# A change to a kernel

A Trainium2 kernel in raw Bass. Each change is traced through the code before it is run; then its result is given, and at the end why.

## The inputs

From the reference program:

~~~python
D_MODEL = 1024
BATCH = 1
SEQ = 1024
DEPTH = 2
CHUNK = 64
N_META = 16
N_A_LAYERS = DEPTH // 2
N_B_LAYERS = DEPTH - N_A_LAYERS
GDN_HEADS = 8
GDN_HEAD_DIM = 128
GDN_WIDTH = GDN_HEADS * GDN_HEAD_DIM
CONV_WIDTH = 4
SB_HEADS = 16
SB_HEAD_DIM = 64
SB_WIDTH = SB_HEADS * SB_HEAD_DIM
SB_BLOCK = 128
D_FF = -(-(8 * D_MODEL) // (3 * 256)) * 256
GDN_IN_COLS = 4 * GDN_WIDTH + 2 * GDN_HEADS
EPS = 1e-6
kernel_name = "yoco_gdn_stickbreaking_hybrid"
_drawn_inputs = setup_inputs
def setup_inputs(seed: int = 0) -> dict:
    key = jax.random.key(seed)
    ks = jax.random.split(key, 20)
    f32 = jnp.float32
    dense = lambda k, shape, fan_in: jax.random.normal(k, shape, f32) * (fan_in ** -0.5)
    gain = lambda k, shape: 1.0 + 0.02 * jax.random.normal(k, shape, f32)
    dt = jnp.exp(jax.random.uniform(ks[5], (N_A_LAYERS, GDN_HEADS), f32, math.log(1e-3), math.log(1e-1)))
    return {
        "x": jax.random.normal(ks[0], (BATCH, SEQ, D_MODEL), f32),
        "meta_tokens": jax.random.normal(ks[1], (N_META, D_MODEL), f32),
        "gdn_norm_g": gain(ks[2], (N_A_LAYERS, D_MODEL)),
        "gdn_w_in": dense(ks[3], (N_A_LAYERS, D_MODEL, GDN_IN_COLS), D_MODEL),
        "gdn_conv_w": dense(ks[4], (N_A_LAYERS, CONV_WIDTH, 3 * GDN_WIDTH), CONV_WIDTH),
        "gdn_a_log": jnp.log(jax.random.uniform(ks[6], (N_A_LAYERS, GDN_HEADS), f32, 1.0, 16.0)),
        "gdn_dt_bias": dt + jnp.log(-jnp.expm1(-dt)),
        "gdn_onorm_g": gain(ks[7], (N_A_LAYERS, GDN_HEAD_DIM)),
        "gdn_w_out": dense(ks[8], (N_A_LAYERS, GDN_WIDTH, D_MODEL), GDN_WIDTH),
        "kv_norm_g": gain(ks[9], (D_MODEL,)),
        "w_kv": dense(ks[10], (D_MODEL, 2 * SB_WIDTH), D_MODEL),
        "sb_norm_g": gain(ks[11], (N_B_LAYERS, D_MODEL)),
        "sb_w_q": dense(ks[12], (N_B_LAYERS, D_MODEL, SB_WIDTH), D_MODEL),
        "sb_w_o": dense(ks[13], (N_B_LAYERS, SB_WIDTH, D_MODEL), SB_WIDTH),
        "ffn_norm_g": gain(ks[14], (DEPTH, D_MODEL)),
        "ffn_w_gate_up": dense(ks[15], (DEPTH, D_MODEL, 2 * D_FF), D_MODEL),
        "ffn_w_down": dense(ks[16], (DEPTH, D_FF, D_MODEL), D_FF),
        "final_norm_g": gain(ks[17], (D_MODEL,)),
    }
def setup_inputs(seed=0):
    import zlib
    import numpy as np
    out = dict(_drawn_inputs(seed))
    spreads = {}
    factors = {'gdn_onorm_g': 4.438,
     'kv_norm_g': 5.395,
     'sb_norm_g': 8.0,
     'ffn_norm_g': 3.021,
     'final_norm_g': 2.872}
    for name, (base, spread) in spreads.items():
        noise = np.random.default_rng([zlib.crc32(name.encode()), seed]).standard_normal(out[name].shape)
        drawn = base * np.exp(spread * noise) if base else spread * noise
        out[name] = __import__('jax').numpy.asarray(drawn.astype(out[name].dtype))
    for name, factor in factors.items():
        out[name] = (out[name] * factor).astype(out[name].dtype)
    return out
~~~

## The kernel

This version passes the check below. Parts that the changes do not touch are left out, as marked.

~~~python
import concourse.bass as bass
from concourse import mybir
from contextlib import ExitStack
F32 = mybir.dt.float32
F32R = mybir.dt.float32r
BF16 = mybir.dt.bfloat16
ALU = mybir.AluOpType
ACT = mybir.ActivationFunctionType
D = 1024
KT = D // 128
SEQ = 1024
META = 16
# ... lines 13 to 31 left out
FG = FF // 256
# ... lines 33 to 83 left out
GP = 2 * FG
DOWN_K = [(0, 4), (4, 4), (8, 3)]
NP = GP + 4 * len(DOWN_K)
RING = (4, 5)
STEPS = [(p, i) for i in (0, 2, 6, 1, 3, 4, 5) for p in range(2)] + [(p, i) for p in range(2, GP) for i in range(7)]
for _p in range(GP, NP, 4):
    STEPS += [(p, i) for i in range(5) for p in (_p, _p + 1)] + [(p, i) for p in (_p, _p + 1) for i in (5, 6)]
    STEPS += [(p, i) for p in (_p + 2, _p + 3) for i in range(7)]
STEP_NO = {s: n for n, s in enumerate(STEPS)}
# ... lines 93 to 101 left out
ADDS = [(p, i, w, r) for p, i in STEPS for w, r in adds(p, i)]
READ_FROM = [max([e + 1 for e in range(a) if ADDS[e][0] == v[0] and ADDS[e][2] == v[3]], default=0) for a, v in enumerate(ADDS)]
FIRST_ADD = {s: min([a for a, v in enumerate(ADDS) if v[:2] == s], default=None) for s in STEPS}
READ_OUT = [max([a + 1 for a, v in enumerate(ADDS) if STEP_NO[v[:2]] <= n], default=0) for n in range(len(STEPS))]
COMPLETE = {(p, b): max(a + 1 for a, v in enumerate(ADDS) if v[0] == p and v[2] == b) for p in range(NP) for b in BLOCKS}
COMPLETE_STEP = {(p, b): max(STEP_NO[v[:2]] for v in ADDS if v[0] == p and v[2] == b) for p in range(NP) for b in BLOCKS}
GATE_STEP = {k: 8 if k == (0, (0, 0)) else COMPLETE_STEP[k] for k in COMPLETE_STEP if k[0] < GP and k[0] % 2 == 0}
FINISH_AT = {}
for _p in range(0, GP, 2):
    for _n, _b in enumerate(BLOCKS):
        FINISH_AT.setdefault(GATE_STEP[_p, _b] + 3, []).append((_p, _n))
for _p in [p for p in range(NP) if p % 2 or p >= GP]:
# ... lines 114 to 117 left out
for _p in range(2, NP):
    _n = STEP_NO[_p, 0]
    _turn = (_p - GP) % 4 if _p >= GP else 3
# ... lines 121 to 125 left out
INTO_NO = {s: n for n, s in enumerate([s for n in sorted(FINISH_AT) for s in FINISH_AT[n] if s[0] >= GP])}
TILE_ORDER = [0, 1, 2, 3, 4, 5, 7, 6]
def tiles_of(p):
    return 4 if p < GP else DOWN_K[(p - GP) // 4][1]
def operand_of_step(n):
    p, i = STEPS[n]
    return ((p - GP) // 4, i) if p >= GP and (p - GP) % 4 == 0 else None
def ahead(n, ring):
    new = [n + ring - 1] if ring == 4 else [4, 5] if n == 1 else [n + 4]
    return [w for w in new if w < len(STEPS)]
# ... lines 136 to 139 left out
Y_AT = {len(STEPS) - 5: [0, 1], len(STEPS) - 3: [2, 3], len(STEPS) - 2: [4, 5]}
REFILL_AT = {STEP_NO[GP + 4 * c, 0] + (-2, -1, 1, 2, 4, 5, 7)[i]: (c, i) for c in range(len(DOWN_K)) for i in range(7)}
def trunk(nc, x, meta_tokens, gdn_norm_g, gdn_w_in, gdn_conv_w, gdn_a_log, gdn_dt_bias, gdn_onorm_g,
# ... lines 143 to 163 left out
    with ctx:
# ... lines 165 to 174 left out
        class Mill:
# ... lines 176 to 182 left out
            def weight_block(self, p, i):
# ... lines 184 to 187 left out
                if p < GP:
# ... lines 189 to 196 left out
            def out_block(self, p, b):
                return (self.ua if p % 2 else self.sg)[:, b[0], b[1], :]
# ... lines 199 to 416 left out
            kdx = pair("kdx", [C, HG])
            egl = core("egl", [128, 3, 8])
            Gt = core("Gt", [128, 8, C])
        with ExitStack() as a:
            raw = [a.enter_context(nc.sbuf_tensor(f"raw{s}", [128, D], F32)) for s in range(4)] + raw45
        WL = [keep(f"WL{s}", [128, D], F32R) for s in range(4)] + WL45
        WH = [keep(f"WH{s}", [128, D], F32R) for s in range(4)] + WH45
        raw, WL, WH = raw + kraw, WL + kWL, WH + kWH
        YH = keep("YH", [128, KT, L], F32R)
        YL = keep("YL", [128, KT, L], F32R)
        PS = ctx.enter_context(nc.psum_tensor("PS", [128, 8, 512], F32))
        raw_in = [sem(f"raw_in{s}") for s in range(4)]
        raw_in += [None, None] + raw_in
        w_gain, w_hi, w_lo, mm_chunk, taken = (sem(n) for n in ("w_gain", "w_hi", "w_lo", "mm_chunk", "taken"))
        y_hi, y_lo, sq_r, acc_r, ss_r, ssln, r_r = (sem(n) for n in (
            "y_hi", "y_lo", "sq_r", "acc_r", "ss_r", "ssln", "r_r"))
        c_dt = sem("c_dt")
        x_in = [sem(f"x_in{i}") for i in range(4)]
        p_in, cst, cst2, x_tr, x_cpa, x_cpv, p_cp = (sem(n) for n in (
            "p_in", "cst", "cst2", "x_tr", "x_cpa", "x_cpv", "p_cp"))
        y_lp, x_ss, x_rc, x_dg, x_rb, x_r = (sem(n) for n in ("y_lp", "x_ss", "x_rc", "x_dg", "x_rb", "x_r"))
        ab_in, ab_h, ab_l, ab_mm, ab_cp, sml = (sem(n) for n in (
            "ab_in", "ab_h", "ab_l", "ab_mm", "ab_cp", "sml"))
        conv = sem("conv")
        ob = sem("ob")
        stored = [sem("stored0"), sem("stored1")]
        o_out = [sem(f"o_out{i}") for i in range(4)]
        block = ctx.enter_context(nc.Block())
        SQ0 = {P_GO: 0, P_KV: 24, P_O: 27}
        ACC0 = {P_GO: 0, P_KV: 21, P_O: 30}
        R0 = {P_GO: 0, P_KV: 2, P_O: 5}
        SQ_END, R_END = 43, 7
        Y0 = {"x": 0, P_KV: 9}
        cs = {}
        for n in ("ss kk tr x xu ft ks up op sp oss rn eg dec vt xc mh ml uf oc orn dm kn nt att u kd r us snew on "
                  "sq m0 lt qk sm2").split():
            cs[n] = [sem(f"c_{n}{g}") for g in range(2)]
        dm0, lt0 = sem("dm0"), sem("lt0")
        c_load, c_loadv, c_gb, c_gs, c_gate, c_s0, x_hi, x_lo, x_lp = (sem(n) for n in (
            "c_load", "c_loadv", "c_gb", "c_gs", "c_gate", "c_s0", "x_hi", "x_lo", "x_lp"))
        def by_head(t):
            return t.rearrange("p (h j) -> p h j", h=HG)
        def lower(t, v):
            first, step, count, width = BELOW[v]
            lead = max(0, first + width - step)
            return t[..., lead:lead + step * count].rearrange(("p (m w) -> p m w" if len(t.shape) == 2 else "p h (m w) -> p h m w"),
                                                              w=step)[..., first - lead:first - lead + width]
        def upper(t, v):
            b, count = 2 << v, BELOW[v][2]
            if v == 4:
                return t[..., 0:96].rearrange(("p (m w) -> p m w" if len(t.shape) == 2 else "p h (m w) -> p h m w"), w=32)[..., 0:3:2, :]
            return t[..., 0:2 * b * count].rearrange(("p (m w) -> p m w" if len(t.shape) == 2 else "p h (m w) -> p h m w"),
                                                     w=2 * b)[..., 0:b]
        def split(t, v):
            return t.rearrange(("p (m w) -> p m w" if len(t.shape) == 2 else "p h (m w) -> p h m w"), w=BELOW[v][3])
        def since(ended, n):
            return ended[0], ended[1] + n
        spare = iter([(cs[n][g], NC) for n in "ss kk tr ft ks up op oss us r sq m0 eg vt kn dm nt att kd uf".split() for g in range(2)]
                     + [(cs[n][g], 6 * NC) for n in "x xu xc u lt".split() for g in range(2)]
                     + [(cs[n][g], 2 * NC) for n in "qk rn dec oc orn on".split() for g in range(2)]
                     + [(cs[n][g], NC - 1) for n in "sp sm2 snew".split() for g in range(2)])
        for m in mills:
            (m.f_sum, m.f_hi, m.f_lo, m.f_mm, m.f_t, m.f_d, m.f_s, m.f_g, m.f_r, m.f_a, m.f_x, m.f_h, m.q_a, m.q_b, m.q_c, m.q_lo,
             m.q_t, m.q_p, m.q_g, m.d_hi, m.d_lo, m.st_a, m.st_b, m.st_c, m.st_d) = (next(spare) for _ in range(25))
            m.x_raw = [next(spare) for _ in range(7)]
            m.f_raw = [next(spare) for _ in range(2)]
        def out_free(m, p, b):
            n = BLOCKS.index(b)
            if p < 2:
                return [(ss_r, R0[P_O] + 2)] if m.layer and p == 0 and b[1] else []
            if p <= GP + 1:
                g = p // 2
                if p % 2 == 0:
                    return [since(m.f_a, 4 * (g - 1) + n + 1) if n in (1, 3) else since(m.st_c, 16 * g)]
                return [since({0: m.st_a, 1: m.st_d, 2: m.st_b, 3: m.st_d}[n], 16 * g)]
            return [since(m.f_h, INTO_NO[p - 2, n] + 1)]
        def step_done(p, i):
            return STEP_NO[p, i] + 1
        t_load = [sem("t_load0"), sem("t_load1")]
        (t_vload, t_hi, t_lo, t_zero, t_z, t_kp, t_km, t_p, t_tr, t_ca, t_pv, t_ot, t_oh, t_ol) = (
            sem(f"t_{n}") for n in "vload hi lo zero z kp km p tr ca pv ot oh ol".split())
        PSf = PS[:, :, :].rearrange("p b n -> p (b n)")
        def keys_of(j):
            return (KL0, KH0, QS0) if j == 0 else (set_o if j % 2 else set_e)
        PARTS = [2] * 8 + [1] * 8 + [2] * 8
        def stored_by(l):
            return 16 * (16 + sum(PARTS[l % 2:l + 1:2]))
        def dvT_of(j):
            return dvT1 if j else dvT0
        def dV_of(j):
            return dV12[j % 2] if j else dV0
        def P_of(U):
            return (PB, Psm)[U % 2][U // 2 % 2]
        def PT_of(U):
            return (PTb, PTs)[U % 2][U // 2 % 2]
        def tail_of(U):
            return 512 if U % 2 else 1024
        def q_bank(m, ch):
            return 5 - ch if m % 2 else 6 + ch
        def weights_of(ph, j):
            w = {P_GO: w_go, P_KV: w_kvv, P_Q: w_q, P_O: w_o}[ph]
            return w[:, :, ds(j * 128, 128)]
        def slot3(t):
            return t[:, :].rearrange("p (k n) -> p k n", k=KT)
        TILES = [(0, META, 8)] + [(META + 128 * t, 128, t) for t in range(8)]
        IN_JOBS = [(h, s) for h in range(GH) for s in range(3)] + [(h, 3) for h in range(GH)]
        QKV = 3 * GH
        GO_ORDER = [(0, 0), (1, 0), (0, 1), (1, 1), (2, 0), (2, 1), (3, 0), (3, 1), (0, 2), (1, 2), (2, 2), (3, 2)] + [(l, ch) for l in range(4, 8) for ch in range(3)]
        GO_BANK = [6, 7, 2, 3, 0, 1, 6, 7, 4, 5] + [i % 6 for i in range(8, 10)] + [i % 6 for i in range(12, 24)]
        GO_PREV = [max([v for v in range(i) if GO_BANK[v] == GO_BANK[i]], default=-1) for i in range(24)]
        PLACE = {P_GO: {lc: i for i, lc in enumerate(GO_ORDER)},
                 P_O: {(l, ch): 2 * l + ch for l in range(8) for ch in range(2)}}
        X_GROUP = [0, 0, 1, 1, 2, 2, 2, 3, 3]
        ON_POOL = (2, 4, 6, 8)
        OPENED = {(0, 0): 1, (1, 0): 2, (0, 1): 3, (1, 1): 4, (0, 2): 5, (1, 2): 6}
        Y_NEED = [(3, 1), (4, 3), (5, 4)]
        @block.sync
        def _(sp):
            def in_weight(j):
                h, s = IN_JOBS[j]
                sp.dma_start(slot3(raw[j % 4]), w_in[:, :, h * 128 + s * D:h * 128 + s * D + 128]).then_inc(raw_in[j % 4], 16)
            xv = x[0].rearrange("(t p) n -> p t n", p=128)
            sp.dma_start(xin[0:META, 8, :], meta_tokens).then_inc(x_in[0], 16)
            sp.dma_start(xin[:, 0:1, :], xv[:, 0:1]).then_inc(x_in[0], 16)
            in_weight(0)
            sp.dma_start(xin[:, 1:3, :], xv[:, 1:3]).then_inc(x_in[1], 16)
            sp.wait_ge(x_in[0], 32)
            sp.dma_start(xin[:, 3:6, :], xv[:, 3:6]).then_inc(x_in[2], 16)
            in_weight(1)
            sp.dma_start(xin[:, 6:8, :], xv[:, 6:8]).then_inc(x_in[3], 16)
            in_weight(2)
            in_weight(3)
            sp.dma_start(wab[:, :, 0:16], w_in[:, :, 4 * D:4 * D + 16]).then_inc(ab_in, 16)
            sp.dma_start(alog[:, :], gdn_a_log[0:1, :].broadcast_to([C, 8])).then_inc(c_dt, 16)
            sp.dma_start(dtb[:, :], gdn_dt_bias[0:1, :].broadcast_to([C, 8])).then_inc(c_dt, 16)
            for j in range(4, 4 * GH):
                sp.wait_ge(mm_chunk, OPENED[j - 4, 2] if j < 6 else 3 * (j - 3))
                in_weight(j)
                if j == 12:
                    sp.wait_ge(sml, SMALL)
                    sp.dma_start(s_g.rearrange("c h j -> (c h) j"), gT[:, :]).then_inc(c_gs, 16)
                if j == 30:
                    sp.wait_ge(c_gs, 16)
                    sp.dma_start(gBc[:, :, :], s_g[0:1].broadcast_to([128, 8, C])).then_inc(c_gb, 16)
                    for b in range(2):
                        sp.wait_ge(stored[b], 8 * QKV)
                    sp.dma_start(Xqk[:, :, :], s_in[0, :, 0:16 * C].rearrange("p (t j) -> p t j", j=C)).then_inc(c_load, 16)
                    sp.dma_start(Xv[:, :, :], s_in[0, :, 16 * C:24 * C].rearrange("p (t j) -> p t j", j=C)).then_inc(c_loadv, 16)
# ... lines 565 to 600 left out
            def raw_pair(m, p):
                if p < GP:
# ... lines 603 to 605 left out
                else:
                    c, j = divmod(p - GP, 4)
# ... lines 608 to 614 left out
            def keep_first(m, g):
                sp.wait_ge(*since(m.f_a, 4 * g + 2))
                sp.dma_start(kept(m, g, 0, 2), m.ua[:, :, 0, :]).then_inc(m.st_a[0], 16)
            def keep_rest(m, g):
                sp.wait_ge(*since(m.f_a, 4 * g + 3))
                sp.dma_start(kept(m, g, 2, 1), m.ua[:, 1, 1:2, :]).then_inc(m.st_b[0], 16)
                sp.wait_ge(*since(m.f_x, 4 * g + 2))
                sp.dma_start(kept(m, g, 3, 2), m.sg[:, :, :, :].rearrange("p m h n -> p (m h) n")[:, 0:4:3, :]).then_inc(m.st_c[0], 16)
                sp.wait_ge(*since(m.f_x, 4 * g + 4))
                sp.dma_start(kept(m, g, 5, 2), m.ua[:, :, :, :].rearrange("p m h n -> p (m h) n")[:, 1:3, :]).then_inc(m.st_d[0], 16)
            def refill(m, c, i):
                k0, kn = DOWN_K[c]
                q = X_OF[i]
                sp.wait_ge(*since(m.f_mm, step_done(GP + 4 * c - 1, i)))
                sp.wait_ge(*since({0: m.st_a, 1: m.st_a, 6: m.st_b, 2: m.st_c, 3: m.st_c, 4: m.st_d, 5: m.st_d}[q], 16 * (k0 + kn)))
                sp.dma_start(m.q_full(q, 0, kn), s_a[m.layer][k0:k0 + kn, KEPT[q]].rearrange("g p n -> p g n")).then_inc(m.x_raw[i][0], 16)
            def loads(m):
                for p in range(NP):
                    if p % 2 == 0 and 2 <= p <= GP:
                        keep_rest(m, p // 2 - 1)
                    chunk = (p + 1 - GP) // 4 if p + 1 >= GP and (p + 1 - GP) % 4 == 0 and p + 1 < NP else None
# ... lines 636 to 643 left out
                    if p % 2 and p < GP:
# ... lines 645 to 660 left out
            sp.wait_ge(*since(m.f_mm, len(STEPS)))
# ... lines 662 to 703 left out
            sp.wait_ge(*since(mills[1].f_mm, len(STEPS)))
# ... lines 705 to 713 left out
        def _(pool):
# ... lines 715 to 750 left out
            for i in ON_POOL:
                t0, n, _ = TILES[i]
                pool.wait_ge(y_hi, i + 1)
                pool.tensor_tensor(YL[:, :, t0:t0 + n], hT[:, :, t0:t0 + n], YH[:, :, t0:t0 + n].bitcast(F32),
                                   ALU.subtract).then_inc(y_lp, 1)
# ... lines 756 to 813 left out
            for c in range(-1, NC + 1):
                levels, t, h = 0 <= c < NC, c - 1, c + 1
                tail, head = 0 <= t, h < NC
                if levels:
                    mask(c, 4, 0)
                    decayed(c, 1, 0)
                    mask(c, 1, 1)
                if head and h:
                    squares(h, 0)
                if levels:
                    mask(c, 2, 1)
                    mask(c, 3, 1)
                    decayed(c, 1, 1)
                    mask(c, 5, 0)
                if tail and t < NC - 1:
                    fade(t, 0)
                if levels:
                    mask(c, 4, 1)
                if tail and t < NC - 1:
                    fade(t, 1)
                if head and h:
                    squares(h, 1)
                if head:
                    decayed(h, 0, 0)
                if levels:
                    mask(c, 5, 1)
                    mask(c, 6, 0)
                if head:
                    first_mask(h, 0)
                if levels:
                    mask(c, 6, 1)
                if head:
                    mask(h, 1, 0)
                    first_mask(h, 1)
                    decayed(h, 0, 1)
                    mask(h, 2, 0)
                    mask(h, 3, 0)
                if c == -1:
                    for g in range(2):
                        pool.memset(S[g][:, :], 0.0).then_inc(c_s0, 1)
                        pool.memset(X5[g][0:64, :], 0.0).then_inc(c_s0, 1)
            t0, n = ALL_CH[1]
            for g in range(2):
                pool.wait_ge(x_hi, 3 + g)
                pool.tensor_tensor(XL[:, HG * g:HG * g + HG, t0:t0 + n], onx[:, HG * g:HG * g + HG, t0:t0 + n],
                                   XH[:, HG * g:HG * g + HG, t0:t0 + n].bitcast(F32), ALU.subtract).then_inc(x_lp, 1)
            def mill(m):
                def weight_sum(p, i):
                    a11, a21 = m.weight_block(p, 0), m.weight_block(p, 3)
                    if i == 5:
                        pool.wait_ge(*since(m.f_raw[p % 2], 16 * (p // 2 + 1)))
                        out, a, b, op = m.weight_block(p, 5), a21, m.weight_block(p, 4), ALU.add
                    elif i == 3:
                        pool.wait_ge(*since(m.f_sum, SUM_NO[p, 5] + 1))
                        out, a, b, op = a21, a21, a11, ALU.subtract
                    elif i == 1:
                        pool.wait_ge(*since(m.f_sum, SUM_NO[p, 3] + 1))
                        pool.wait_ge(*since(m.f_lo, step_done(p, 0)))
                        out, a, b, op = a11, m.weight_block(p, 5), a11, ALU.subtract
                    else:
                        pool.wait_ge(*since(m.f_sum, SUM_NO[p, 1] + 1))
                        pool.wait_ge(*since(m.f_lo, step_done(p, 2)))
                        out, a, b, op = m.weight_block(p, 6), m.weight_block(p, 2), a11, ALU.subtract
                    pool.tensor_tensor(out, a, b, op).then_inc(m.f_sum[0], 1)
                def gate_scaled(p, n):
                    g, b = p // 2, BLOCKS[n]
                    pool.wait_ge(*since(m.f_g, 4 * g + n + 1))
                    pool.tensor_tensor(m.out_block(p, b), m.out_block(p, b), m.factor(b[1]), ALU.mult).then_inc(m.f_r[0], 1)
                def activated(p, n):
                    g, b = p // 2, BLOCKS[n]
# ... lines 884 to 889 stand in the diff
                    pool.wait_ge(*since(m.f_d, COMPLETE[p, b]))
                    if c:
                        pool.wait_ge(*since(m.f_h, INTO_NO[p - 4, n] + 1))
                    dst = m.half_stream(2 * j + b[0], b[1])
                    pool.tensor_tensor(dst, dst, m.out_block(p, b), ALU.add).then_inc(m.f_h[0], 1)
                ph = m.before
                for l in range(8):
                    if l:
                        for ch, (t0, n) in enumerate(ph.chunks):
                            pool.wait_ge(sq_r, SQ0[ph] + ph.nch * l + ch + 1)
                            pool.tensor_tensor(m.sums[ch], m.sums[ch], m.square[:, 0:n], ALU.add).then_inc(acc_r, 1)
                    if l < 4:
                        pool.wait_ge(taken, m.ready(l))
                        pool.tensor_tensor(m.q_full(3, l, 1)[:, 0, :], m.half_stream(l, 1), m.half_stream(l, 0), ALU.subtract).then_inc(m.q_p[0], 1)
                    for p, i in {3: [(0, 5), (0, 3)], 4: [(1, 5), (1, 3)], 5: [(0, 1)], 6: [(1, 1)]}.get(l, []):
                        weight_sum(p, i)
                weight_sum(0, 6)
                weight_sum(1, 6)
                pool.wait_ge(*since(m.q_g, 8))
                pool.wait_ge(*since(m.q_t, 4))
                pool.tensor_tensor(m.q_full(2, 0, 4), m.q_full(2, 0, 4), m.q_full(4, 0, 4), ALU.subtract).then_inc(m.q_p[0], 1)
                for n in range(4, len(STEPS) + 4):
                    for p, i in SUM_AT.get(n, []):
                        weight_sum(p, i)
                    for p, b in FINISH_AT.get(n, []):
                        if p >= GP:
# ... lines 916 to 921 stand in the diff
            def store(l):
                m, b, n = l % 8, l % 2, L if l < 16 else SEQ
                pool.wait_ge(t_lo, l + 1)
                if l // 8 != 1:
                    pool.dma_start((s_kh, None, s_qh)[l // 8][m], partH[b][:, 0:n].bitcast(F32)).then_inc(stored[b], 16)
                    pool.dma_start((s_kl, None, s_ql)[l // 8][m], partL[b][:, 0:n].bitcast(F32)).then_inc(stored[b], 16)
                else:
                    pool.dma_start(s_dv[m], partL[b][:, :].bitcast(F32)).then_inc(stored[b], 16)
            def unseen(unit):
                n = z_place(unit)[1]
                last = P_of(unit)[:, n - 128:n]
                pool.wait_ge(t_kp, unit + 1)
                pool.affine_select(out=last, in_=last, compare_op=ALU.is_ge, fill=1.0, base=-1,
                                   pattern=[[-1, 128]], channel_multiplier=1).then_inc(t_km, 1)
            for l in range(23):
                if l == 22:
                    unseen(0)
                    unseen(1)
                store(l)
                if l == 19:
                    pool.memset(dV0[:, 0:8, 64:192], 0.0).then_inc(t_zero, 1)
                    pool.memset(dV0[:, 8, :], 0.0).then_inc(t_zero, 1)
            pool.wait_ge(mm_chunk, P_O.mm0)
            for h in range(2):
                pool.memset(PTb[h][:, 1024:1056], 0.0).then_inc(t_zero, 1)
                pool.memset(PTs[h][:, 512:544], 0.0).then_inc(t_zero, 1)
            unseen(2)
            for unit, d in zip((3, 4), dV12):
                pool.memset(d[:, 0:8, 64:192], 0.0).then_inc(t_zero, 1)
                pool.memset(d[:, 8, :], 0.0).then_inc(t_zero, 1)
                unseen(unit)
            store(23)
            for unit in range(5, PAIRS * NU):
                unseen(unit)
            mill(mills[1])
        @block.scalar
        def _(act):
            def hi(s, count):
                act.wait_ge(raw_in[s], count)
                act.activation(WH[s][:, :], raw[s][:, :], ACT.Copy).then_inc(w_hi, 1)
            def hi_scaled(s, count):
                act.wait_ge(w_gain, count)
                act.activation(WH[s][:, :], raw[s][:, :], ACT.Copy).then_inc(w_hi, 1)
            def rsqrt(dst, sums, i):
                act.wait_ge(ss_r, i + 1)
                act.activation(dst, sums, ACT.Ln, bias=epsc[:, 0:1], scale=1.0 / D).then_inc(ssln, 1)
                act.wait_ge(ssln, i + 1)
                act.activation(dst, dst, ACT.Exp, scale=-0.5).then_inc(r_r, 1)
            act.dma_start(prow[0:96, :], gdn_conv_w[0].rearrange("w (t p) -> (w t) p", p=128)).then_inc(p_in, 16)
            for col, v in ((GN, gdn_norm_g[0]), (KVN, kv_norm_g), (SBN, sb_norm_g[0])):
                act.dma_start(prow[col:col + 8, :], v.rearrange("(t p) -> t p", p=128)).then_inc(p_in, 16)
            act.dma_start(prow[ON:ON + 1, :], gdn_onorm_g).then_inc(p_in, 16)
            act.dma_start(prow2[0:16, :], ffn_norm_g.rearrange("l (t p) -> (l t) p", p=128)).then_inc(p_in, 16)
            act.dma_start(prow2[16:24, :], final_norm_g.rearrange("(t p) -> t p", p=128)).then_inc(p_in, 16)
            act.preload_act_table_set(LOG_EXP)
            act.wait_ge(cst, 10)
            for i, (t0, n, _) in enumerate(TILES):
                act.wait_ge(x_tr, 2 * i + (1 if i < 2 else 3))
                act.activation(hT[:, 0:4, t0:t0 + n], PS[:, 4 + 2 * (i % 2), :].rearrange("p (k n) -> p k n", k=4)[:, :, 0:n],
                               ACT.Copy).then_inc(x_cpa, 1)
                if i == 3:
                    hi_scaled(0, 1)
                act.wait_ge(x_cpa, i + 1)
                act.wait_ge(x_cpv, i + 1)
                act.activation(YH[:, :, t0:t0 + n], hT[:, :, t0:t0 + n], ACT.Copy).then_inc(y_hi, 1)
                if i == 5:
                    hi_scaled(1, 2)
            for i, (t0, n, t) in enumerate(TILES):
                if i:
                    act.wait_ge(x_ss, i)
                act.activation(sqx[0:n, :], xin[0:n, t, :], ACT.Square, accum_out=rcol[0:n, i:i + 1]).then_inc(x_ss, 1)
# ... lines 993 to 1176 left out
            def stream_high(t):
                m, p = mills[0], GP + 8 + t // 2
# ... lines 1179 to 1181 left out
                elif t < 4:
                    act.wait_ge(*since(m.f_lo, len(STEPS)))
                elif t < 6:
                    act.wait_ge(*since(m.f_mm, step_done(NP - 1, 2)))
                else:
                    act.wait_ge(*since(m.f_mm, len(STEPS)))
                act.activation(y_high(t), hT[:, t, :], ACT.Copy).then_inc(y_hi, 1)
            def mill(m):
                ph = m.before
                def block_high(n):
                    p, i = STEPS[n]
# ... lines 1193 to 1200 left out
                def first_sum(p):
# ... lines 1202 to 1204 left out
                    act.activation(m.parts(m.out_block(p, (1, 0))), m.acc(STEP_NO[p, 0]), ACT.Copy).then_inc(m.f_t[0], 1)
                def gated(p, n):
                    act.wait_ge(*since(m.f_s, 4 * (p // 2) + n + 1))
                    act.activation(m.out_block(p, BLOCKS[n]), m.out_block(p, BLOCKS[n]), ACT.Silu).then_inc(m.f_g[0], 1)
# ... lines 1209 to 1250 left out
                for n in range(1, len(STEPS) + 1):
# ... lines 1252 to 1265 left out
                    p, i = STEPS[n - 1]
                    if i == 0:
                        first_sum(p)
                    if n > 1:
                        for p in range(0, GP, 2):
# ... lines 1271 to 1383 left out
        def _(dve):
            def lo(s, count):
                dve.wait_ge(w_hi, count)
                dve.tensor_tensor(WL[s][:, :], raw[s][:, :], WH[s][:, :].bitcast(F32), ALU.subtract).then_inc(w_lo, 1)
# ... lines 1388 to 1391 left out
            def low(i):
                t0, n, _ = TILES[i]
                dve.wait_ge(y_hi, i + 1)
                dve.tensor_tensor(YL[:, :, t0:t0 + n], hT[:, :, t0:t0 + n], YH[:, :, t0:t0 + n].bitcast(F32),
                                  ALU.subtract).then_inc(y_lo, 1)
# ... lines 1397 to 1471 left out
            def first_differences(h, g):
# ... lines 1473 to 1476 left out
                for i in range(HG):
                    y = dve.scalar_tensor_tensor(dec[g][:, i * C:(i + 1) * C], gBc[0:C, HG * g + i, :],
                                                 sm[:, h, HG * g + i:HG * g + i + 1], negm[:, :], ALU.subtract, ALU.add)
# ... lines 1480 to 1531 left out
            def differences(h, g):
                if h:
                    first_differences(h, g)
                dve.tensor_tensor(kdx[g][:, :].unsqueeze(2), gBc[0:C, HG * g:HG * g + HG, C - 1:C],
                                  sm[:, h, HG * g:HG * g + HG].unsqueeze(2), ALU.subtract).then_inc(cs["dm"][g], 1)
# ... lines 1537 to 1583 left out
            def residue(t, g):
# ... lines 1585 to 1588 left out
                dve.tensor_tensor(Ru[g][:, :], V[t % 2][g][:, :], PS[0:C, 4 + g, :], ALU.subtract).then_inc(cs["r"][g], 1)
# ... lines 1590 to 1611 left out
            def low(ch, g):
                t0, n = ALL_CH[ch]
                dve.wait_ge(x_hi, 2 * ch + g + 1)
                dve.tensor_tensor(XL[:, HG * g:HG * g + HG, t0:t0 + n], onx[:, HG * g:HG * g + HG, t0:t0 + n],
                                  XH[:, HG * g:HG * g + HG, t0:t0 + n].bitcast(F32), ALU.subtract).then_inc(x_lo, 1)
# ... lines 1617 to 1656 left out
                if head and h:
                    unit(h, 1)
                if head:
                    scores(h, 0)
                if levels:
                    add_u(c, 3, 0)
                if c == NC - 1:
                    lo(0, P_GO.job0 + 1)
                if head:
                    scores(h, 1)
                if levels:
                    add_u(c, 4, 1)
                    add_u(c, 4, 0)
                if c == NC - 1:
                    lo(1, P_GO.job0 + 2)
                if head:
                    keys(h, 0)
                if levels:
                    residue(c, 0)
                if tail:
                    gated(t, 1)
                if head:
                    first_m(h, 0)
                if levels:
                    add_u(c, 5, 0)
                    add_u(c, 5, 1)
                if head:
                    first_m(h, 1)
            gated(NC - 1, 0)
            low(2, 0)
            low(2, 1)
            def stream_low(t):
                dve.wait_ge(y_hi, Y0[P_KV] + TILE_ORDER.index(t) + 1)
                dve.tensor_tensor(y_low(t), hT[:, t, :], y_high(t).bitcast(F32), ALU.subtract).then_inc(y_lo, 1)
            def mill(m):
                ph = m.before
                def block_low(n):
                    p, i = STEPS[n]
                    kn = tiles_of(p)
                    dve.wait_ge(*since(m.f_hi, n + 1))
                    dve.tensor_tensor(m.RL[n % m.ring][:, 0:kn, :], m.weight_block(p, i), m.RH[n % m.ring][:, 0:kn, :].bitcast(F32),
                                      ALU.subtract).then_inc(m.f_lo[0], 1)
                def gained_low(q, k, t, h, high, count):
                    dve.wait_ge(*since(high, count))
                    dve.scalar_tensor_tensor(m.q_low(q, k, 1)[:, 0, :], m.half_stream(t, h), m.gain_of(t),
                                             m.q_high(q, k, 1)[:, 0, :].bitcast(F32), ALU.mult, ALU.subtract).then_inc(m.q_lo[0], 1)
                def gained_less(q, k, t, h, less):
                    dve.scalar_tensor_tensor(m.q_full(q, k, 1)[:, 0, :], m.half_stream(t, h), m.gain_of(t),
                                             m.q_full(less, k, 1)[:, 0, :], ALU.mult, ALU.subtract).then_inc(m.q_t[0], 1)
                def whole_low(q, high, count):
                    dve.wait_ge(*since(high, count))
                    dve.tensor_tensor(m.q_low(q, 0, 4), m.q_full(q, 0, 4), m.q_high(q, 0, 4).bitcast(F32), ALU.subtract).then_inc(m.q_lo[0], 1)
                def evict(n):
                    p, i = STEPS[n]
                    z = m.acc(n)
                    for j, (w, r) in enumerate(adds(p, i)):
                        a = FIRST_ADD[p, i] + j
                        if j == 0:
                            dve.wait_ge(*since(m.f_mm, n + 1))
                        if READ_FROM[a]:
                            dve.wait_ge(*since(m.f_d, READ_FROM[a]))
                        elif r == (1, 0):
                            dve.wait_ge(*since(m.f_t, p + 1))
                        if not any(ADDS[e][0] == p and ADDS[e][2] == w for e in range(a)):
                            for free in out_free(m, p, w):
                                dve.wait_ge(*free)
                        dve.tensor_tensor(m.parts(m.out_block(p, w)), z, m.parts(m.out_block(p, r)), ALU.add).then_inc(m.f_d[0], 1)
                def scaled(p, n):
                    b = BLOCKS[n]
                    dve.wait_ge(*since(m.f_d, COMPLETE[p, b]))
# ... lines 1727 to 1743 stand in the diff
                    dve.tensor_tensor(m.q_low(X_OF[i], 0, kn), m.q_full(X_OF[i], 0, kn), m.q_high(X_OF[i], 0, kn).bitcast(F32),
                                      ALU.subtract).then_inc(m.d_lo[0], 1)
                def residual(l, ch):
                    t0, n = ph.chunks[ch]
                    place = PLACE[ph][l, ch]
                    dve.wait_ge(mm_chunk, ph.mm0 + place + 1)
                    bank = 2 * (l % 2) + ch if m.layer else GO_BANK[place]
                    dst = hT[:, l, t0:t0 + n]
                    dve.tensor_tensor(dst, PS[:, bank, 0:n], dst, ALU.add).then_inc(taken, 1)
                if m.layer:
                    for s in (2, 3):
                        lo(s, ph.job0 + s + 1)
                else:
                    for l, ch in GO_ORDER[2:10]:
                        residual(l, ch)
                for l in range(8):
                    for ch in range(ph.nch):
                        if m.layer or PLACE[ph][l, ch] >= 10:
                            residual(l, ch)
                    if 0 < l < 5:
                        lo((l - 1) % 4, ph.job0 + l + 4)
                    for k in second_tiles(m, l):
                        dve.wait_ge(taken, m.ready(k + 4))
                        dve.wait_ge(*since(m.q_g, k + 1))
                        gained_less(4, k, k + 4, 1, 3)
                    gained_low(l // 4, l % 4, l, 0, m.q_a, l + 1)
                    if l >= 4:
                        block_low(l - 4)
                for k in range(4):
                    gained_low(6, k, 4 + k, 1, m.q_c, k + 1)
                for n in range(1, len(STEPS) + 1):
                    for w in ahead(n, m.ring):
                        block_low(w)
                    if n == 2:
                        dve.wait_ge(*since(m.q_t, 4))
                        for k in range(4):
                            gained_less(5, k, 4 + k, 0, 4)
                        dve.wait_ge(*since(m.q_p, 5))
                        dve.wait_ge(*since(m.q_t, 8))
                        whole_low(4, m.q_b, 4)
                    evict(n - 1)
                    for p in range(0, GP, 2):
# ... lines 1786 to 1794 stand in the diff
                        whole_low(5, m.q_c, 6)
                    if n == 9:
                        whole_low(3, m.q_c, 7)
                    if n in REFILL_AT:
                        refill_low(*REFILL_AT[n])
                    if m.layer == 0 and n in Y_AT:
                        for t in Y_AT[n]:
                            stream_low(t)
                    if m.layer == 0 and n == len(STEPS) - 1:
                        gain(6, KVN, 16 * (P_KV.slot0[0] + 1))
            def result(t):
                z = PS[:, :, :].rearrange("p b n -> p (b n)")[:, 512 * OUT_BANK[t]:512 * OUT_BANK[t] + D]
                if t == 0:
                    dve.wait_ge(c_dt, 48)
                dve.wait_ge(r_r, R_END + t + 1)
                dve.scalar_tensor_tensor(fo1[:, t % 4, :], z, fsq1[:, t:t + 1], gB1[:, :], ALU.mult, ALU.mult).then_inc(x_cpv, 1)
            def squares(ch):
                n, b, a = ALL_CH[ch][1], ch % 2, ACC0[P_KV] + 3 * ch
                dve.wait_ge(sq_r, SQ0[P_KV] + ch + 1)
                for i, w in enumerate((4, 2, 1)):
                    dve.wait_ge(acc_r, a + i)
                    dve.tensor_tensor(sqb[:, b, 0:w, 0:n], sqb[:, b, 0:w, 0:n], sqb[:, b, w:2 * w, 0:n], ALU.add).then_inc(acc_r, 1)
            def scan(U):
                n = z_place(U)[1]
                dve.wait_ge(t_km, U + 1)
                P = P_of(U)[:, 0:n][:, ::-1]
                dve.tensor_tensor_scan(P, P, P, 1.0, ALU.mult, ALU.bypass).then_inc(t_p, 1)
            def low_part(l):
                m, b, n = l % 8, l % 2, L if l < 16 else SEQ
                x = obuf[:, b, 0:n]
                if l > 1:
                    dve.wait_ge(stored[b], stored_by(l - 2))
                if l // 8 == 1:
                    dve.wait_ge(taken, TAKEN0[P_KV] + 3 * (l + 1))
                    d = partL[b][:, :].bitcast(F32)
                    dve.tensor_tensor(d[:, 1:L], x[:, 0:L - 1], x[:, 1:L], ALU.subtract)
                    dve.tensor_scalar(d[:, 0:1], x[:, 0:1], -1.0, None, ALU.mult)
                    dve.tensor_copy(bias[:, m, 0, :], x[:, 0:SEQ].rearrange("p (i q) -> p i q", q=128)[:, :, 127])
                    dve.tensor_copy(bias[:, m, 1, :], x[:, META:L].rearrange("p (i q) -> p i q", q=128)[:, :, 127]).then_inc(t_lo, 1)
                else:
                    dve.wait_ge(t_hi, l + 1 if l < 8 else l - 7)
                    dve.tensor_tensor(partL[b][:, 0:n], x, partH[b][:, 0:n].bitcast(F32), ALU.subtract).then_inc(t_lo, 1)
            def project():
                lo(6, P_KV.job0 + 1)
                stream_low(7)
                stream_low(6)
                gain(7, KVN, 16 * (P_KV.slot0[1] + 1))
                lo(7, P_KV.job0 + 2)
                squares(0)
                gain(8, KVN, 16 * (P_KV.slot0[2] + 1))
                lo(8, P_KV.job0 + 3)
                squares(1)
                gain(9, KVN, 16 * (P_KV.slot0[3] + 1))
                squares(2)
                for l in range(P_KV.jobs + P_Q.jobs):
                    ph, m, b = (P_KV, l, l % 2) if l < P_KV.jobs else (P_Q, l - P_KV.jobs, l % 2)
                    if l == P_KV.jobs + P_Q.jobs - 1:
                        scan(0)
                        scan(1)
                    if l > 1:
                        dve.wait_ge(t_lo, l - 1)
                    else:
                        dve.wait_ge(stored[b], 16 * 16)
                    for ch, (t0, n) in enumerate(ph.chunks):
                        o0 = t0 - ph.chunks[0][0]
                        if l == 0:
                            dve.wait_ge(r_r, R0[P_KV] + ch + 1)
                        dve.wait_ge(mm_chunk, ph.mm0 + ph.nch * m + ch + 1)
                        bank = ph.nch * b + ch if ph is P_KV else q_bank(m, ch)
                        dve.tensor_tensor(obuf[:, b, o0:o0 + n], PS[:, bank, 0:n], rs[:, t0:t0 + n],
                                          ALU.mult).then_inc(taken, 1)
# ... lines 1866 to 1883 left out
            def pair_result(j):
                dve.wait_ge(t_oh, j + 1)
                dve.tensor_tensor(XL[:, j, META:L], oT[:, :], XH[:, j, META:L].bitcast(F32), ALU.subtract).then_inc(t_ol, 1)
# ... lines 1887 to 1897 left out
            for ch in (1, 0):
# ... lines 1899 to 1901 left out
                dve.tensor_tensor(XL[:, PAIRS - 1, cols], oT[:, 512 * ch:512 * ch + 512], XH[:, PAIRS - 1, cols].bitcast(F32),
                                  ALU.subtract).then_inc(t_ol, 1)
# ... lines 1904 to 1907 left out
        def _(pe):
# ... lines 1909 to 2256 left out
            def mill(m):
                ph = m.before
                def product(n):
                    p, i = STEPS[n]
# ... lines 2261 to 2281 left out
                def drained(n):
                    return since(m.f_d, READ_OUT[n]) if STEPS[n][1] else since(m.f_t, STEPS[n][0] + 1)
# ... lines 2284 to 2299 left out
                for n in range(len(STEPS)):
# ... lines 2301 to 2379 left out
            def project():
# ... lines 2381 to 2392 left out
                for l in range(P_KV.jobs + P_Q.jobs):
# ... lines 2394 to 2404 left out
                    if l < 2:
                        pe.wait_ge(*since(mills[0].f_d, READ_OUT[len(STEPS) - 2 + l]))
# ... lines 2407 to 2428 left out
            def final(t):
                b = OUT_BANK[t]
                pe.wait_ge(*since(mills[1].f_h, 4 * (NP - GP)))
# ... lines 2432 to 2475 left out
~~~

## The check

Each version is built for the chip and then run in the instruction-level simulator with its race detector on. The run must end, and the outputs must be finite and agree with the reference within bounds. A version can fail by a data race, a semaphore race, a deadlock, NaN or inf, wrong values, a read of memory that it has not written, or a refusal by the build. The simulator fills memory that was never written with NaN and refuses most reads of bytes that still belong to an earlier tile.

## Change 1, to the kernel above

~~~diff
--- before.py
+++ after.py
@@ -884,6 +884,17 @@
                     pool.wait_ge(*since(m.f_d, COMPLETE[p, b]))
                     pool.wait_ge(*since(m.f_r, 4 * g + n + 1))
                     pool.tensor_tensor(m.out_block(p, b), m.out_block(p, b), m.out_block(p - 1, b), ALU.mult).then_inc(m.f_a[0], 1)
+                def down_operands(g):
+                    p = 2 * g + 1
+                    b11, b12, b21, b22 = (m.out_block(p, b) for b in ((0, 0), (0, 1), (1, 0), (1, 1)))
+                    pool.wait_ge(*since(m.f_a, 4 * g + 4))
+                    pool.tensor_tensor(m.out_block(p - 1, (1, 1)), b12, b22, ALU.subtract).then_inc(m.f_x[0], 1)
+                    pool.tensor_tensor(m.out_block(p - 1, (0, 0)), b12, b11, ALU.subtract).then_inc(m.f_x[0], 1)
+                    pool.wait_ge(*since(m.f_x, 4 * g + 2))
+                    pool.tensor_tensor(b12, b22, m.out_block(p - 1, (0, 0)), ALU.subtract).then_inc(m.f_x[0], 1)
+                    pool.wait_ge(*since(m.f_x, 4 * g + 3))
+                    pool.wait_ge(*since(m.st_a, 16 * (g + 1)))
+                    pool.tensor_tensor(b21, b21, b12, ALU.subtract).then_inc(m.f_x[0], 1)
                 def into_stream(p, n):
                     b = BLOCKS[n]
                     c, j = divmod(p - GP, 4)
@@ -916,6 +927,8 @@
                             into_stream(p, b)
                         elif p % 2:
                             activated(p, b)
+                            if b == 3:
+                                down_operands(p // 2)
                         else:
                             gate_scaled(p, b)
             mill(mills[0])
@@ -1727,17 +1740,6 @@
                     if p == 0:
                         dve.wait_ge(r_r, R0[ph] + b[1] + 1)
                     dve.tensor_tensor(m.out_block(p, b), m.out_block(p, b), m.factor(b[1]), ALU.mult).then_inc(m.f_s[0], 1)
-                def down_operands(g):
-                    p = 2 * g + 1
-                    b11, b12, b21, b22 = (m.out_block(p, b) for b in ((0, 0), (0, 1), (1, 0), (1, 1)))
-                    dve.wait_ge(*since(m.f_a, 4 * g + 4))
-                    dve.tensor_tensor(m.out_block(p - 1, (1, 1)), b12, b22, ALU.subtract).then_inc(m.f_x[0], 1)
-                    dve.tensor_tensor(m.out_block(p - 1, (0, 0)), b12, b11, ALU.subtract).then_inc(m.f_x[0], 1)
-                    dve.wait_ge(*since(m.f_x, 4 * g + 2))
-                    dve.tensor_tensor(b12, b22, m.out_block(p - 1, (0, 0)), ALU.subtract).then_inc(m.f_x[0], 1)
-                    dve.wait_ge(*since(m.f_x, 4 * g + 3))
-                    dve.wait_ge(*since(m.st_a, 16 * (g + 1)))
-                    dve.tensor_tensor(b21, b21, b12, ALU.subtract).then_inc(m.f_x[0], 1)
                 def refill_low(c, i):
                     kn = DOWN_K[c][1]
                     dve.wait_ge(*since(m.d_hi, 7 * c + i + 1))
@@ -1786,9 +1788,6 @@
                         for b in range(4):
                             if GATE_STEP[p, BLOCKS[b]] == n - 1:
                                 scaled(p, b)
-                    p, i = STEPS[n - 1]
-                    if i == 0 and p % 2 == 0 and 2 <= p <= GP:
-                        down_operands(p // 2 - 1)
                     if n == 6:
                         whole_low(2, m.q_c, 5)
                     if n == 8:
~~~

### Trace

1. The diff, in order.
   - Hunk 1 adds `down_operands(g)` to the Pool `mill`. It has four subtracts over `m.ua` and `m.sg` blocks, waits on `f_a`, `f_x` and `st_a`, and increments `f_x`.
   - Hunk 2 calls it from the Pool step loop after `activated(p, 3)` for odd `p`.
   - Hunk 3 removes the same function from the Vector `mill`.
   - Hunk 4 removes the Vector call, which stood after `evict(n - 1)` when step `n - 1` had `i == 0` with `p` even, 2 to GP.

2. Names and operands on Pool. `m.out_block` returns slices of `m.ua` (odd `p`) or `m.sg` (even `p`). The Pool `activated` already multiplies these blocks in place, so they can be SBUF only, and the Trainium skill's PSUM page bars Pool from PSUM alone. `b` in the loop is the integer from `FINISH_AT`, as `activated(p, n)` indexes `BLOCKS[n]`; `b == 3` therefore tests an index, not a tuple. The operands are legal and the shapes unchanged.

3. Does the Pool wait for its own future increment? The new function waits `since(m.f_a, 4 * g + 4)`, and only Pool's `activated` increments `f_a`.
   - `keep_first` stores `m.ua[:, :, 0, :]` after `f_a` reaches 4g+2, so blocks (0,0) and (1,0) come first.
   - `keep_rest` stores (1,1) after 4g+3, which leaves (0,1) fourth.
   - `out_free` gives n = 0 to `st_a`, n = 2 to `st_b`, and n = 1, 3 to `st_d`. That matches `BLOCKS` as (0,0), (1,0), (1,1), (0,1).
   - The `out_free` count `4 * (g - 1) + n + 1` also takes the increments in index order.

   So n = 3 is the last of a group. For g = 0 the wait is for 4, for g = 5 for 24, for g = 10 for 44, each after four calls in that group. The wait can be met.

4. Waits inside the four subtracts, for g = 0.
   - Op 1 writes sg(1,1) from b12 and b22, giving `f_x` 1.
   - Op 2 writes sg(0,0) from b12 and b11, giving 2.
   - Op 3 waits for 2 and writes b12 = b22 − sg(0,0), giving 3.
   - Op 4 waits for 3 and `st_a` 16, then writes b21, giving 4.

   The dependent pairs each carry a wait. The `st_a` wait protects the stored (1,0) from being overwritten. `activated` read sg(0,0) and sg(1,1) before, and its completions are covered by the `f_a` wait.

5. Can the `st_a` wait block Pool for ever? `keep_first` needs only `f_a` 4g+2, already passed by then. Its place in `loads` lies in omitted lines 645 to 660, and the raw loads before it wait on lines also left out. Nothing printed closes a cycle.

6. The stores read what the ops write. `st_c` stores sg blocks 0 and 3 after `f_x` 4g+2, which covers ops 1 and 2. `st_d` stores ua blocks 1 and 2 after 4g+4, which covers ops 3 and 4. `f_x` now has Pool as its only incrementer, in place of Vector as its only one, so the counts keep their meaning.

7. Next, who overwrites the blocks that these ops read? The removed Vector block stood ahead of later `evict` calls on the same queue, and its own wait for `f_x` 4g+3 had op 3 complete before the evictions there. That ordering disappears, and only `out_free` remains. For even `p` up to GP:
   `return [since(m.f_a, 4 * (g - 1) + n + 1) if n in (1, 3) else since(m.st_c, 16 * g)]`.
   For p = 2, block (0,0) (n = 0) needs only `st_c` at 16.

8. Does `st_c` at 16 imply that op 3 has read sg(0,0)? SP issues that store after
   `sp.wait_ge(*since(m.f_x, 4 * g + 2))`, with g = 0, so after `f_x` 2. Op 3 starts after the same value and only then raises `f_x` to 3. The wait for `f_x` 4 is on SP after the `st_c` store has been issued, and guards only `st_d`. Thus op 3 and the store are siblings of one event, and completion of the store says nothing about op 3. The overwrite can follow the store alone.

9. Is there another path from op 3 to the eviction into sg(0,0) of p = 2? The eviction also waits `f_mm`, and either `f_d` or `f_t`.
   - `f_t` comes from `first_sum`, which writes block (1,0). By `out_free` that block is due `f_a` 4(g−1)+2 = 2, which is before the ops; the wait lines themselves are omitted.
   - `f_d` comes from Vector itself, and no other printed Vector wait names `f_x`.
   - `f_mm` follows weight operands split by ScalarE and Vector up to four steps ahead (`ahead` gives `n + 4` or `n + 3`), so Pool's `weight_sum` for the early steps of p = 2 must be issued well before those steps.
   - `down_operands(0)` is issued only once p = 1 is complete, after `activated(1, 3)`. The sums it follows cannot order it, and those early products do not need a later Pool sum.

   `SUM_AT` and the odd `FINISH_AT` entries are in omitted lines, so this branch rests on the look-ahead and not on the exact step. The old Vector call after step (p, 0), ahead of the remaining evictions, is what the printed code had for this order.

10. A middle and the last trip. For g = 5, p = 12 waits `st_c` 96, issued after `f_x` 22, while op 3 raises 23. For g = FG − 1, p = GP waits `st_c` 16·FG, issued after 4(FG−1)+2. The gap in this wait repeats in each group and in both mills.

11. Other overwritten reads.
   - sg(1,1) is only written by op 1, and the `st_c` store follows it.
   - ua(0,1) and ua(1,0) are freed by `st_d`, after `f_x` 4g+4.
   - ua(1,1) is freed by `st_b`, issued after `f_a` 4g+3, and op 3 reads it. Evictions of the next odd `p` start from its (1,0), due `st_d`, through `f_t`, so the printed free list orders that later case if `first_sum` applies it.

   The exposed access is op 3's read of sg(0,0).

12. Timing. The store takes over 2 µs by the Trainium skill's DMA page, so Pool would often finish reading first and the values may come out right. That is duration and not an order; the race detector looks for an order between the two accesses. A deadlock through omitted SP waits remains possible but unsupported. The forecast is a data race between Pool's read of sg(0,0) in the third subtract and Vector's eviction for the next even `p`.

Verdict before the run: it fails with a data race (chance of passing: 14 in 100).

### Result

The version failed with a data race.

~~~text
RaceCondition: Single-core race (core 0)
WRITE(sg_0) without proper synchronization with prior op READ(sg_0) which is Pool instruction #357, but this WRITE is only synchronized with Pool instructions through #356.
Prior Instruction I-1802 :  PL TensorTensor wait:S[c_up0]>=12 out=[dt.float32@ua_0_set+520:[[2080, 128], [1, 520]]] in=[dt.float32@ua_0_set+1560:[[2080, 128], [1, 520]], dt.float32@sg_0_set:[[2080, 128], [1, 520]]] op=AluOpType.subtract  update:S[c_up0]++1
Current Instruction I-11006 : DVE TensorTensor wait:S[c_m01]>=26 out=[dt.float32@sg_0_set:[[2080, 128], [1, 520]]] in=[dt.float32@PS_set+1024:[[4096, 128], [512, 2], [1, 260]], dt.float32@sg_0_set+1040:[[2080, 128], [1, 520]]] op=AluOpType.add  update:S[c_tr1]++1
~~~

## Trying a fix

Step 8 found it: Pool #357, waiting c_up0>=12 (f_x 2 over base 10), is op 3 reading sg_0; #356 is op 2. Vector's c_m01>=26 is st_c 16. A repair can put op 3 before that store, which frees the block at every eviction.

~~~diff
--- before.py
+++ after.py
@@ -619,5 +619,5 @@
                 sp.wait_ge(*since(m.f_a, 4 * g + 3))
                 sp.dma_start(kept(m, g, 2, 1), m.ua[:, 1, 1:2, :]).then_inc(m.st_b[0], 16)
-                sp.wait_ge(*since(m.f_x, 4 * g + 2))
+                sp.wait_ge(*since(m.f_x, 4 * g + 3))
                 sp.dma_start(kept(m, g, 3, 2), m.sg[:, :, :, :].rearrange("p m h n -> p (m h) n")[:, 0:4:3, :]).then_inc(m.st_c[0], 16)
                 sp.wait_ge(*since(m.f_x, 4 * g + 4))
~~~

Each st_c completion now follows op 3, so evictions into sg(0,0) follow its read, as do the later odd evictions into ua(0,0) and ua(1,1) on Vector's queue. Op 3 needs only f_x 4g+2, so the stronger wait closes no new cycle; op 4 waits for 4g+3, so its increment is ordered. The remaining risk is Pool's st_a wait against left-out SP loads, which the early stop may have hidden. Chance of passing: 84 in 100.

The patched version passed the check.

The simulator run found no race, deadlock or wrong value; nothing ran on a chip. The patch cures the fault with slightly more order than needed: the `st_c` store and the third subtract both read sg(0,0), and their overlap is given up. "Every eviction" is too wide: `out_free` asks for `st_c` only for n = 0 and 2 of even p, 2 to GP. Cover for odd p = GP + 1 likely rests on left-out `adds`.

## Why change 1 failed

A write on one engine must be ordered by semaphores with another engine's access to the same bytes; the message shows that this write was not, and the Trainium skill's overview calls unsynchronised access a real hazard. Before the change the read and the eviction shared the Vector queue, with `down_operands` and its own wait for `f_x` 4g+3 ahead of the later evictions. A chip is exposed too, though the store's 2 µs or more may often hide it (not run).

The trace in hindsight. Step 8 decided it: op 3 and the store are "siblings of one event". Steps 7 and 9 supplied the freed block and the lost order on Vector, and they hold.

Step 11 is incomplete: it skips ua(0,0), which subtract 2 reads and which p = 3 frees by `st_a` alone, a store issued after `f_a` 4g+2. Vector's earlier eviction of p = 2 into sg(0,0) covers it, since that waits for `st_c`, issued after subtract 2. For ua(1,1), which subtract 3 reads, step 11 leaned on omitted `first_sum` lines. In the patched version the same earlier eviction covers that block as well, because `st_c` now follows subtract 3.

Steps 5 and 9 also rested on omitted lines (`loads`, `SUM_AT`); the message settles step 9's doubt. The patched version's run ended, so step 5's possible deadlock did not appear there.

To carry over. When reads move from the engine that later overwrites a buffer to another engine, check every free condition of that buffer for each moved read. A store's completion proves that its own read is done and that what it waited for has happened, but not that another read started by the same semaphore value has finished.
